# A change to a kernel

A Trainium2 kernel in Tile. Each change is traced through the code before it is run; then its result is given, and at the end why.

## The inputs

From the reference program:

~~~python
D_MODEL = 1024
BATCH = 1
SEQ = 1024
DEPTH = 1
CHUNK = 64
HEAD_DIM = 64
M_HEADS = 4
R_HEADS = 6
W_HEADS = 6
M_WIDTH = M_HEADS * HEAD_DIM
R_WIDTH = R_HEADS * HEAD_DIM
W_WIDTH = W_HEADS * HEAD_DIM
MIX_WIDTH = M_WIDTH + R_WIDTH + W_WIDTH
CONV_WIDTH = 4
W_LORA = 64
A_LORA = 64
G_LORA = 128
D_FF = -(-8 * D_MODEL // (3 * 256)) * 256
M_COLS = 4 * M_WIDTH + 2 * M_HEADS
R_COLS = 4 * R_WIDTH
W_COLS = 3 * W_WIDTH + W_LORA + A_LORA + G_LORA
P_COLS = M_COLS + R_COLS + W_COLS
RMS_EPS = 1e-6
HEAD_LN_EPS = 1e-5
RWKV_LN_EPS = 64e-5
ROPE_BASE = 10000.0
M_INIT = -1e30
kernel_name = "hybrid_mlstm_retention_rwkv7_trunk"
_first_inputs = setup_inputs
_narrow_inputs = setup_inputs
~~~

The reference program's inputs, by name, type and shape:

~~~text
x: float32 [1, 1024, 1024]
w_in: float32 [1, 1024, 3976]
ln1_g: float32 [1, 1024]
ln2_g: float32 [1, 1024]
lnf_g: float32 [1024]
m_conv: float32 [1, 4, 512]
m_b_i: float32 [1, 4]
m_b_f: float32 [1, 4]
m_ln_g: float32 [1, 256]
rw_mu: float32 [1, 1408]
rw_w0: float32 [1, 384]
rw_w_up: float32 [1, 64, 384]
rw_a0: float32 [1, 384]
rw_a_up: float32 [1, 64, 384]
rw_g_up: float32 [1, 128, 384]
rw_k_k: float32 [1, 384]
rw_k_a: float32 [1, 384]
rw_r_k: float32 [1, 384]
rw_ln_g: float32 [1, 384]
rw_ln_b: float32 [1, 384]
w_out: float32 [1, 1024, 1024]
w_gate: float32 [1, 1024, 2816]
w_up: float32 [1, 1024, 2816]
w_down: float32 [1, 2816, 1024]
~~~

## The kernel

This version passes the check below. Parts that the changes do not touch are left out, as marked.

~~~python
# ... lines 1 to 5 stand in the diff
import concourse.tile as tile
from concourse import mybir
from concourse._compat import with_exitstack
F32 = mybir.dt.float32
F32R = mybir.dt.float32r
AF = mybir.ActivationFunctionType
ALU = mybir.AluOpType
AX = mybir.AxisListType
PSUM = bass.MemoryType.PSUM
DRAM = bass.MemoryType.DRAM
P = 128
T = 1024
D = 1024
HF = 512
KT = 8
# ... lines 21 to 27 left out
VEC = {}
# ... lines 29 to 36 left out
CST = {}
_n = 0
for _name, _w in (
    ("ident", 128), ("bones", 128), ("ind", 2), ("mask_k", 64), ("mask_r", 64), ("reset", 128), ("causal", 128), ("center", 128),
# ... lines 41 to 46 left out
def trunk_kernel(ctx: ExitStack, tc: tile.TileContext, a: dict, out: bass.AP):
    nc = tc.nc
    V, S, G, PE, SY = nc.vector, nc.scalar, nc.gpsimd, nc.tensor, nc.sync
    const = ctx.enter_context(tc.tile_pool(name="const", bufs=1))
    act = ctx.enter_context(tc.tile_pool(name="act", bufs=4))
    dram = ctx.enter_context(tc.tile_pool(name="dram", bufs=1, space=DRAM))
    WRAW, WHL = 3, 4
# ... lines 54 to 64 left out
    vec = const.tile([P, NVEC], F32, name="vec")
    SY.dma_start(out=vec, in_=a["vec"])
    def vc(name, i=0):
        lo = VEC[name][0] + i
        return vec[:, lo:lo + 1]
    def cc(name):
        lo, hi = CST[name]
        return cst[:, lo:hi]
    def split_hi(hi, src, scale=1.0):
        S.activation(hi, src, AF.Copy, scale=scale)
    def split_lo(lo, src, hi, eng=None):
        (eng or V).tensor_tensor(lo, src, hi.bitcast(F32), ALU.subtract)
# ... lines 77 to 80 left out
        SY.dma_start(out=raw, in_=src)
        return raw
    def w_split(raw, eng=None):
        hi, lo = (w_tile(*raw.shape[1:], n, F32R, WHL) for n in ("whi", "wlo"))
        split_hi(hi, raw)
        split_lo(lo, raw, hi, eng)
        return [(hi[:, j, :], lo[:, j, :]) for j in range(hi.shape[1])]
# ... lines 88 to 90 left out
        return split_parts([w_part(src[:, k:k + 4]) for k in (0, 4)], eng)
    def three(ps, w, xh, xl, ks=range(KT)):
        for k in ks:
# ... lines 94 to 101 stand in the diff
        live = [[0.0, None, g] for g in gens + sharing]
        holder = None
        while live:
            ready = [math.inf if (holder and s is not holder and s[2] in sharing) else
# ... lines 106 to 112 stand in the diff
                live.remove(s)
            elif isinstance(got, str):
                s[0], s[1] = clock[0], got
            else:
                clock[0] += got[0]
                s[0], s[1] = clock[0] + got[1], None
# ... lines 119 to 125 stand in the diff
            for j, s in enumerate(acc):
                PE.matmul(ps[:, t:t + 1], lhsT=s[:, t * P:(t + 1) * P], rhs=ones1, start=(j == 0), stop=(j == len(acc) - 1))
        ms = pool.tile([P, KT], F32, name="ms", tag=f"ms{tag}")
        V.tensor_scalar(ms[:, :ntt], ps[:, :ntt], 1.0 / D, RMS_EPS, ALU.mult, ALU.add)
        G.tensor_tensor(dst[:, :ntt], ms[:, :ntt], neghalf[:, :ntt], ALU.pow)
    def rms_expand(ps, rstd, t0, n):
        for t in range(n):
            PE.matmul(ps[:, t * P:(t + 1) * P], lhsT=rstd[:, t0 + t:t0 + t + 1].broadcast_to([P, P]),
                      rhs=ident, start=True, stop=True)
    two = (0, 1)
    ym_dram = [dram.tile([HF, 256], F32, name=f"ym_dram{h}", tag=f"ym_dram{h}") for h in two]
    yw_dram = [dram.tile([2, P, HF], F32, name=f"yw_dram{h}", tag=f"yw_dram{h}") for h in two]
    gate_dram = [dram.tile([6, P, HF], F32, name=f"gate_dram{h}", tag=f"gate_dram{h}") for h in two]
    add_dram = [dram.tile([3, P, HF], F32, name=f"add_dram{h}", tag=f"add_dram{h}") for h in two]
    mqk_dram = [dram.tile([4, P, HF], F32, name=f"mqk_dram{h}", tag=f"mqk_dram{h}") for h in two]
    v_dram = [dram.tile([HF, 2048], F32, name=f"v_dram{h}", tag=f"v_dram{h}") for h in two]
    GT = const.tile([P, 2, KT, 4], F32, name="GT")
    rstd = const.tile([P, KT], F32, name="rstd_x")
    rdec = const.tile([P, KT, 6], F32, name="rdec")
    rhalf = const.tile([P, KT], F32, name="rhalf")
    RS = const.tile([P, T], F32, name="RS")
    def rows_of(q):
        return slice(q * 64, (q + 1) * 64)
    big = ctx.enter_context(tc.tile_pool(name="big", bufs=2))
    ph1 = ctx.enter_context(ExitStack())
# ... lines 151 to 158 stand in the diff
            return t[:, 0:HF]
        n = int(np.prod(shape[1:]))
        v = t[:shape[0], 0:n]
# ... lines 162 to 166 left out
    xh, xl = zip(*([act.tile([P, KT, HF], F32R, name="act", tag="act") for _ in two] for _ in two))
    raw = [big.tile([P, KT, HF], F32, name="x_raw", tag="E") for _ in two]
    cst = const.tile([P, NCST], F32, name="cst")
    def load_x(h, k, n=2):
        SY.dma_start(out=raw[h][:, k:k + n], in_=a["xT"][:, k:k + n, h * HF:(h + 1) * HF])
# ... lines 172 to 180 left out
    SY.dma_start(out=cst, in_=a["cst"])
    first += [w_cm(2), [sb.tile([P, KT, P], F32, name="first_w", tag="kb")]]
    SY.dma_start(out=first[2][0], in_=a["w_cm"][5])
    for k in (0, 2, 4, 6):
        load_x(1, k)
# ... lines 186 to 191 stand in the diff
    V.tensor_scalar(omu, vec[:, VEC["mu"][0]:VEC["mu"][1]], -1.0, 1.0, ALU.mult, ALU.add)
    hka = const.tile([P, 3], F32, name="hka")
    V.tensor_scalar(hka, vec[:, VEC["k_a"][0]:VEC["k_a"][1]], 0.5, None, ALU.mult)
    oka = const.tile([P, 3], F32, name="oka")
    V.tensor_scalar(oka, vec[:, VEC["k_a"][0]:VEC["k_a"][1]], -0.5, 1.0, ALU.mult, ALU.add)
    hw0 = const.tile([P, 3], F32, name="hw0")
    V.tensor_scalar(hw0, vec[:, VEC["w0"][0]:VEC["w0"][1]], 0.5, None, ALU.mult)
    ha0 = const.tile([P, 3], F32, name="ha0")
    V.tensor_scalar(ha0, vec[:, VEC["a0"][0]:VEC["a0"][1]], 0.5, None, ALU.mult)
    up = sb.tile([P, 384], F32, name="up", tag="up")
    SY.dma_start(out=up, in_=a["wa_up"])
    sums = [[tmp(name="sqa") for _ in two] for _ in two]
    def split_x(h, k):
        xt, hi = raw[h][:, k, :], xh[h][:, k, :]
        S.activation(hi, xt, AF.Copy, scale=vc("ln1_g", k))
        V.scalar_tensor_tensor(xl[h][:, k, :], in0=xt, scalar=vc("ln1_g", k), in1=hi.bitcast(F32),
                               op0=ALU.mult, op1=ALU.subtract)
    def square_x(h, k):
        xt, acc = raw[h][:, k, :], sums[h][k % 2]
        sq = tmp(name="sq") if k > 1 else acc
        S.activation(sq, xt, AF.Square)
# ... lines 213 to 226 left out
    def scale_x():
        h = len(scaled)
        scaled.append(h)
        rms_stats(sb, sums[h], 4, "a", rstd[:, 4 * h:4 * h + 4])
        ps = misc_tile()
        rms_expand(ps, rstd, 4 * h, 4)
        S.copy(out=RS[:, h * HF:(h + 1) * HF], in_=ps)
        if h:
            G.tensor_scalar(rhalf, rstd, 0.5, None, ALU.mult)
            G.tensor_tensor(rdec, rstd.unsqueeze(2).broadcast_to([P, KT, 6]),
                            cc("kdec").unsqueeze(1).broadcast_to([P, KT, 6]), ALU.mult)
# ... lines 238 to 245 left out
    w_hi, w_lo = (sb.tile([P, KT, P], F32R, name="first_hl", tag="X", bufs=2) for _ in two)
# ... lines 247 to 249 left out
    def proj(*tiles, ws=None, between=iter(())):
        ws = ws or [load_w(a["w_cm"][idx], V) for idx, _ in tiles]
        for h in range(2):
            for (idx, done), w in zip(tiles, ws):
                ps = acc_tile()
                for ks in QUARTERS:
                    three(ps, w, xh[h], xl[h], ks)
                    next(between, None)
                    if ks.stop < KT:
                        yield PART, 0.0, True
                done(h, ps)
                yield (PART, 0.0, True) if h == 0 or w is not ws[-1] else (PART, 0.0)
# ... lines 262 to 265 left out
    carries = sb.tile([P, 11], F32, name="carry", tag="carry")
# ... lines 267 to 287 left out
    def rwkv_proj():
        rp = lambda: tmp((P, HF + 1), "rp")
        tiles = [shift_mix(0, rp, lambda: sb.tile([P, HF], F32, name="wa", tag="wa", bufs=2), take_wa)]
        for i in range(3):
# ... lines 292 to 299 left out
            if i == 0:
                yield from proj(*tiles[:3], ws=first, between=x_steps())
                tiles = tiles[3:]
            for tile_ in tiles:
# ... lines 304 to 309 stand in the diff
            for h in range(2):
                yield f"rkv{i}{h}"
                if i:
                    yield f"chain{i - 1}{h}"
                yield from rwkv_half(i, h, *(rkv[n, i, h] for n in "rkv"))
    def rwkv_half(i, h, r, k, v):
        ch = slice(i * P, (i + 1) * P)
        pa = misc_tile()
        PE.matmul(pa, lhsT=up[64:128, ch], rhs=wa[h][64:128, :], start=True, stop=True)
        pw = misc_tile()
        PE.matmul(pw, lhsT=up[0:64, ch], rhs=wa[h][0:64, :], start=True, stop=True)
        th = tmp(name="th")
        S.activation(th, pa, AF.Tanh, scale=0.5, bias=ha0[:, i:i + 1])
        kk = tmp(name="kk")
        S.activation(kk, k, AF.Copy, scale=vc("k_k", i))
        t1 = tmp(name="t1")
        S.activation(t1, kk, AF.Square)
        pn = misc_tile()
        for t in range(4):
            PE.matmul(pn[:, 2 * t:2 * t + 2], lhsT=t1[:, t * P:(t + 1) * P], rhs=cc("ind"), start=True, stop=True)
# ... lines 330 to 336 stand in the diff
        pb = misc_tile()
        PE.matmul(pb, lhsT=cc("bones"), rhs=t1, start=True, stop=True)
        V.tensor_tensor(t1, pb, v, ALU.mult)
        S.activation(t1, t1, AF.Identity, bias=vc("ln_b", i))
        SY.dma_start(out=add_dram[h][i], in_=t1)
        X = sb.tile([P, 8, 2, 64], F32, name="X", tag="X", bufs=2)
        pt = misc_tile()
        for t in range(4):
            PE.matmul(pt[:, t * P:(t + 1) * P], lhsT=v[:, t * P:(t + 1) * P], rhs=cc("center"), start=True, stop=True)
        p4 = pt.rearrange("p (t q d) -> p t q d", t=4, q=2)
        S.copy(out=X[64:128, 1::2, 0, :], in_=p4[64:128, :, 0, :])
        S.copy(out=X[0:64, 0::2, 1, :], in_=p4[0:64, :, 1, :])
        S.copy(out=X[64:128, 0::2, 0, :], in_=p4[0:64, :, 0, :])
        S.copy(out=X[0:64, 1::2, 1, :], in_=p4[64:128, :, 1, :])
        cs = tmp(name="cs")
        S.activation(cs, pw, AF.Tanh, scale=0.5, bias=hw0[:, i:i + 1])
        V.tensor_scalar(cs, cs, 0.5, 0.5, ALU.mult, ALU.add)
        for z in (slice(z, z + P) for z in range(0, HF, P)):
            V.tensor_tensor_scan(cs[:, z], data0=cc("reset"), data1=cs[:, z], initial=0.0, op0=ALU.mult, op1=ALU.add)
        er = tmp((P, 8, 65), "er")
        G.memset(er[:, :, 0:1], 1.0)
        S.activation(er[:, :, 1:65], c3(cs), AF.Exp, scale=-EDEC)
        ek = cs
# ... lines 360 to 366 stand in the diff
                PE.matmul(pe[rows_of(q), t * P:(t + 1) * P],
                          lhsT=rn[:, 2 * t + q:2 * t + q + 1].broadcast_to([P, 64]), rhs=ident,
                          start=True, stop=True)
# ... lines 370 to 423 stand in the diff
            for h in range(2):
                yield f"ab{i}{h}"
                E, ab_d = hv_E[i, h]
                MN = sb.tile([P, 32, 32], F32, name="MN", tag="MN")
                R = sb.tile([P, 8, 32], F32, name="R", tag="R")
# ... lines 429 to 435 stand in the diff
                V.tensor_tensor(MN[:, 1:30:2], MN[:, 1:30:2], tv, ALU.add)
                for u in range(1, 31, 2):
                    n, w = (u + 4) // 4, 31 - u
                    tv = sb.tile([P, 256], F32, name="rt", tag="tq", bufs=2)[:, 0:2 * n * w].rearrange("p (s j t) -> p s j t", j=2, t=w)
                    V.tensor_tensor(tv, R[:, 0:n, u:u + 2].unsqueeze(3).broadcast_to([P, n, 2, w]),
                                    MN[:, u:u + 2, u + 1:32].unsqueeze(1).broadcast_to([P, n, 2, w]), ALU.mult)
                    for j in range(2):
                        V.tensor_tensor(R[:, 0:n, u + 1:32], R[:, 0:n, u + 1:32], tv[:, :, j], ALU.add)
                yield 0.0, INV
                r_d = dram.tile([2, 2, 8, 32, 32], F32, name="r_d", tag=f"r_d{i}{h}")
                rf = R.rearrange("p s t -> p (s t)")
                for g in range(4):
                    G.memset(rf[lane(g), g::36], 1.0)
                SY.dma_start(out=r_d.rearrange("b q c (j g) t -> g (b q c) j t", g=4), in_=R)
# ... lines 450 to 475 stand in the diff
    def rwkv_chain_pair(i):
        st = None
        for h in range(2):
            yield f"inv{i}{h}"
            yield f"prep{i}{h}"
            E, X, dl = (hv[i, h][n] for n in ("E", "X", "dl"))
            for c in range(8):
                if c == 7 and h == 0:
                    yield f"prep{i}1"
                if c % 4 == 0:
                    if len(yws) > 1:
                        yield f"out{len(yws) - 2}"
                    yw = sb.tile([P, 4, 64], F32, name="yw", tag="yw", bufs=2)
                    var = sb.tile([P, 4], F32, name="yvar", tag="yvar", bufs=2)
                first, last = h == 0 and c == 0, h == 1 and c == 7
                if first:
                    st = sb.tile([P, 64], F32, name="st", tag="st", bufs=2)
                    G.memset(st, 0.0)
# ... lines 494 to 540 stand in the diff
        yield "gate"
        for i in range(3):
            for h in range(2):
                yield f"prep{i}{h}"
                for b in range(2):
                    n = 4 * i + 2 * h + b
                    sl = slice(b * 256, b * 256 + 256)
                    gate = lambda: sb.tile([P, 256], F32, name="gate", tag="gate", bufs=2)
# ... lines 549 to 554 left out
                    yield f"yw{n}"
                    if i == 2:
                        yield f"proj{h}"
                    yw = yws[n]
                    pt = misc_tile()[:, 0:256]
                    for c in range(4):
                        for q in range(2):
                            o = rows_of(1 - q)
                            PE.matmul(pt[rows_of(q), c * 64:(c + 1) * 64], lhsT=yw[o, c, :], rhs=ident[o, o], start=True, stop=True)
                    signal(f"out{n}", 0.5)
                    V.tensor_tensor(gl, gl, pt, ALU.mult)
                    V.tensor_tensor(gl, gl, add, ALU.add)
                    if i < 2:
                        SY.dma_start(out=yw_dram[h][i][:, sl], in_=gl)
                    else:
# ... lines 570 to 576 stand in the diff
        def take(h, s):
            S.activation(s, s, AF.Tanh, scale=0.5)
            V.tensor_scalar(s, s, 0.5, 0.5, ALU.mult, ALU.add)
# ... lines 580 to 586 left out
        yield from proj(shift_mix(1, lambda: etmp(HF + 1, "gp"), lambda: etmp(name="sgl"), take))
        signal("gate", 5.0)
        yield 5.0, 0.0
    def mlstm_proj(j):
        carry = sb.tile([P, 3], F32, name="carry3", tag="carry3", bufs=2)
# ... lines 592 to 610 left out
        yield from proj((11 + j, conv))
    def tok_proj(g, ts=range(KT)):
        n = 264 if g == 0 else 256
        vh = {0: (0, 4), 5: (0, 4), 6: (0, 2)}.get(g)
        gc = {1: slice(0, 256), 6: slice(128, 256), 7: slice(0, 256)}.get(g)
        nv = vh[1] if vh else 0
        w = []
        for part in [w_part(a[f"w_tm{g}"][:, k:k + 2]) for k in range(0, KT, 2)]:
            if nv:
                heads = part[:, :, 0:64 * nv].rearrange("p k (h d) -> p k h d", d=64)
                mean = sb.tile([P, 2, nv], F32, name="wmean", tag="wmean", bufs=2)
                V.tensor_reduce(mean, heads, AX.X, ALU.add)
                V.tensor_scalar(mean, mean, 1.0 / 64, None, ALU.mult)
                G.tensor_tensor(heads, heads, mean.unsqueeze(3).broadcast_to([P, 2, nv, 64]), ALU.subtract)
            w += w_split(part, V)
        for t in ts:
# ... lines 627 to 648 stand in the diff
                                           in1=cs[:, 1, x:x + 1, :].broadcast_to([P, 4, 32]), op0=ALU.mult, op1=ALU.mult)
                G.tensor_tensor(v4, v4, b4, ALU.add)
            elif vh:
                h0 = 4 * (g - 5)
                V.tensor_tensor(vt[:, 0:64 * nv].rearrange("p (h d) -> p h d", d=64),
                                o[:, 0:64 * nv].rearrange("p (h d) -> p h d", d=64),
                                rdec[:, t, h0:h0 + nv].unsqueeze(2).broadcast_to([P, nv, 64]), ALU.mult)
            if gc:
                S.activation(vt[:, gc], o[:, gc], AF.Tanh, scale=rhalf[:, t:t + 1])
                G.tensor_scalar(vt[:, gc], vt[:, gc], 0.5, 0.5, ALU.mult, ALU.add)
                if g > 1:
# ... lines 660 to 672 stand in the diff
        G.memset(ones, 1.0)
        pt = misc_tile()
        for w in range(2):
            PE.transpose(out=pt[0:32, w * P:(w + 1) * P], in_=GT[:, w].rearrange("p c h -> p (c h)"), identity=ident)
        V.tensor_scalar(gi, pt[0:32, 0:P], vc("b_i")[0:32], None, ALU.add)
        V.tensor_scalar(gf, pt[0:32, P:2 * P], vc("b_f")[0:32], None, ALU.add)
        V.scalar_tensor_tensor(t0, in0=gf, scalar=-1.0, in1=gf, op0=ALU.mult, op1=ALU.min)
        S.activation(t0, t0, AF.Exp)
        S.activation(t0, t0, AF.Ln, bias=1.0)
        V.scalar_tensor_tensor(t0, in0=gf, scalar=0.0, in1=t0, op0=ALU.min, op1=ALU.subtract)
        V.tensor_tensor_scan(gf, data0=ones, data1=t0, initial=0.0, op0=ALU.mult, op1=ALU.add)
        V.tensor_tensor(gg, gi, gf, ALU.subtract)
        V.tensor_tensor_scan(t1, data0=ones, data1=gg, initial=M_INIT, op0=ALU.mult, op1=ALU.max)
        bl_d = dram.tile([2, 32], F32, name="bl_d", tag="bl_d")
        SY.dma_start(out=bl_d[0].unsqueeze(1), in_=t1[:, P - 1:P])
        SY.dma_start(out=bl_d[1].unsqueeze(1), in_=gf[:, P - 1:P])
        m2 = at.tile([4, 2, 8], F32, name="m2", tag="m2")
        for w in range(2):
            SY.dma_start(out=m2[:, w], in_=bl_d[w].rearrange("(c h) -> h c", h=4))
        mp = at.tile([4, 9], F32, name="mp4", tag="mp4")
# ... lines 693 to 695 left out
        SY.dma_start(out=mp_d.rearrange("(c h) -> h c", h=4), in_=mp[:, 0:8])
        mpl = at.tile([32, 1], F32, name="mpl", tag="mpl")
        SY.dma_start(out=mpl, in_=mp_d.unsqueeze(1))
        V.tensor_scalar(t1, t1, mpl, None, ALU.max)
        ng = at.tile([32, 1], F32, name="ngl", tag="ngl")
        V.tensor_scalar(ng, t1[:, P - 1:P], -1.0, None, ALU.mult)
        g_d = dram.tile([32, P], F32, name="g_d", tag="g_d")
        SY.dma_start(out=g_d, in_=t1)
        V.tensor_tensor(gf, gf, t1, ALU.add)
        S.activation(gf, gf, AF.Exp, scale=-1.0)
        S.activation(gi, t1, AF.Exp, scale=-1.0, bias=mpl)
        S.activation(t0, gg, AF.Exp, bias=ng)
        V.tensor_scalar(t0, t0, 0.125, None, ALU.mult)
        dec = at.tile([32, 1], F32, name="dec", tag="dec")
        S.activation(dec, mpl, AF.Exp, bias=ng)
        d_d = dram.tile([32], F32, name="d_d", tag="d_d")
        SY.dma_start(out=d_d.unsqueeze(1), in_=dec)
        decr = at.tile([P, 8, 2], F32, name="decr", tag="decr")
        dfull = at.tile([P, 32], F32, name="dfull", tag="dfull")
        SY.dma_start(out=dfull, in_=d_d.unsqueeze(0).broadcast_to([P, 32]))
        dv = dfull.rearrange("r (c p q) -> r q c p", q=2, p=2)
        for q in range(2):
            S.copy(out=decr[rows_of(q)], in_=dv[rows_of(q), q])
        tok = at.tile([P, 4, 8, 4], F32, name="gtok", tag="gtok")
        pt = misc_tile()
        for w, z in enumerate((gg, gf, gi, t0)):
            PE.transpose(out=pt[:, w * 32:(w + 1) * 32], in_=z, identity=ident[0:32, 0:32])
        S.copy(out=tok, in_=pt[:, 0:P].rearrange("p (w c h) -> p w c h", w=4, c=8))
        mg.update(g_d=g_d, decr=decr, gs=tok[:, 0], emr=tok[:, 1], iw=tok[:, 2], sw=tok[:, 3])
    CS, RR = {}, {}
    def head_norm(y, n, eps, sq, gate):
        S.activation(sq, y, AF.Square)
        var = sb.tile([P, 8], F32, name="var", tag="var", bufs=2)[:, 0:n]
        V.tensor_reduce(var, sq, AX.X, ALU.add)
        norm_factor(y, var, n, eps)
        G.tensor_tensor(y, y, gate, ALU.mult)
    def norm_factor(y, var, n, eps):
        V.tensor_scalar(var, var, 1.0 / 64, eps, ALU.mult, ALU.add)
        G.tensor_tensor(var, var, neghalf[:, 0:n], ALU.pow)
        G.tensor_tensor(y, y, var.unsqueeze(2).broadcast_to([P, n, 64]), ALU.mult)
    def chunk_of(c):
        return c // 4, slice((c % 4) * P, (c % 4) * P + P)
    def mlstm_load(c):
        h2, sl = chunk_of(c)
        qT, kT = (a_tile("mq", 256).rearrange("p (k t) -> p k t", k=2) for _ in two)
        for z, k0 in ((qT, 0), (kT, 2)):
            SY.dma_start(out=z, in_=mqk_dram[h2][k0:k0 + 2, :, sl].rearrange("k p t -> p k t"))
        MV = a_tile("MV", 260).rearrange("p (h d) -> p h d", h=4)
        G.memset(MV[:, :, 64:65], 1.0)
        SY.dma_start(out=MV[:, :, 0:64], in_=v_dram[h2][sl, 0:256].rearrange("p (h d) -> p h d", d=64))
# ... lines 746 to 755 left out
    def mlstm_chunk(c, qT, kT, MV, ws):
        h2, sl = chunk_of(c)
        og = a_tile("og", 256)
        SY.dma_start(out=og, in_=v_dram[h2][sl, 256:512])
        hh = a_tile("hh", 260).rearrange("p (h d) -> p h d", h=4)
        scores = [misc_tile() for _ in two]
        for p in range(2):
            for q, pss in enumerate(scores):
                rows = rows_of(q)
                PE.matmul(pss[:, p * P:(p + 1) * P], lhsT=kT[rows, p, :], rhs=qT[rows, p, :], start=True, stop=True)
        for q, pss in enumerate(scores):
            rows = rows_of(q)
# ... lines 768 to 803 left out
    def mlstm_finish(c, hh, og):
        h2, sl = chunk_of(c)
        y = hh[:, :, 0:64]
        dn = at.tile([P, 4], F32, name="dn", tag="dn", bufs=2)
        V.scalar_tensor_tensor(dn, in0=hh[:, :, 64], scalar=-1.0, in1=hh[:, :, 64], op0=ALU.mult, op1=ALU.max)
# ... lines 809 to 811 left out
        head_norm(y, 4, 1e-5, a_tile("ysq", 256).rearrange("p (h d) -> p h d", d=64), og.rearrange("p (h d) -> p h d", d=64))
        SY.dma_start(out=ym_dram[h2][sl].rearrange("p (h d) -> p h d", d=64), in_=y)
    def ret_load(c):
        h2, sl = chunk_of(c)
        tiles = []
# ... lines 817 to 821 left out
    def ret_chunk(c, qt, kt, RV):
        h2, sl = chunk_of(c)
# ... lines 824 to 834 left out
        for p in range(3):
            for q, pss in enumerate(scores):
                rows = rows_of(q)
                PE.matmul(pss[:, p * P:(p + 1) * P], lhsT=kT[rows, p, :], rhs=qT[rows, p, :], start=True, stop=True)
        for q, pss in enumerate(scores):
            rows = rows_of(q)
# ... lines 841 to 845 left out
            if c:
                for p in range(3):
                    PE.matmul(p3[:, p, :], lhsT=qT[rows, p, :], rhs=RR["t"][rows, p, :], start=(p == 0), stop=False,
                              skip_group_check=True)
            for p in range(3):
                hd = 2 * p + q
                PE.matmul(p3[:, p, :], lhsT=sw[:, p, :], rhs=RV[:, hd * 64:hd * 64 + 64], start=(c == 0), stop=True,
                          skip_group_check=True)
# ... lines 854 to 869 left out
    def ret_finish(c, y):
        h2, sl = chunk_of(c)
        rg = a_tile("rg").rearrange("p (h d) -> p h d", d=64)
        SY.dma_start(out=rg, in_=v_dram[h2][sl, 1664:2048].rearrange("p (h d) -> p h d", d=64))
        head_norm(y, 6, 1e-5, a_tile("ysq").rearrange("p (h d) -> p h d", d=64), rg)
    def ret_store(c, y):
        h2, sl = chunk_of(c)
        yh, yl = yT[h2]
        pt = misc_tile()
# ... lines 879 to 885 left out
    def norms():
        for h in range(2):
# ... lines 888 to 890 left out
            for t in range(0, 4, 2):
# ... lines 892 to 894 left out
                for k in range(2):
                    pt = misc_tile()[:, 0:256]
                    for j in range(2):
                        PE.transpose(out=pt[:, j * P:(j + 1) * P], in_=ym[:, j, k * P:(k + 1) * P], identity=ident)
                    sl = slice(t * P, (t + 2) * P)
                    S.activation(yh[:, k, sl], pt, AF.Copy, scale=vc("m_ln_g", k))
                    V.scalar_tensor_tensor(yl[:, k, sl], in0=pt, scalar=vc("m_ln_g", k), in1=yh[:, k, sl].bitcast(F32),
                                           op0=ALU.mult, op1=ALU.subtract)
                yield 0.4, MIX
            for i in range(2):
                yield f"out{4 * i + 2 * h + 1}"
                yw = tmp(name="ywt")
                SY.dma_start(out=yw, in_=yw_dram[h][i])
                split_hi(yh[:, 5 + i], yw)
                split_lo(yl[:, 5 + i], yw, yh[:, 5 + i])
            yield f"out{9 + 2 * h}"
            yield f"ret{h}"
            signal(f"normed{h}", 2.0)
    def out_tile(h, d, w, between=iter(())):
        x = x2[h]
        ps = acc_tile()
        for ks in QUARTERS:
            three(ps, w, *yT[h], ks)
            next(between, None)
            yield
        V.tensor_tensor(x[:, d, :], x[:, d, :], ps, ALU.add)
        SY.dma_start(out=x2_dram[h][d], in_=x[:, d, :])
        if d == 0:
            sqa2.append(etmp(name="sqa2"))
            S.activation(sqa2[h], x[:, d, :], AF.Square)
        else:
            sq = etmp(name="sq2")
            S.activation(sq, x[:, d, :], AF.Square)
            G.tensor_tensor(sqa2[h], sqa2[h], sq, ALU.add)
        S.activation(x[:, d, :], x[:, d, :], AF.Copy, scale=vc("ln2_g", d))
    def load_residual(h):
        x2.append(big.tile([P, KT, HF], F32, name=f"x2_{h}", tag="E"))
        for d in range(KT):
            SY.dma_start(out=x2[h][:, d, :], in_=a["xT"][:, d, h * HF:(h + 1) * HF])
    def out_proj():
        yield "normed0"
        load_residual(0)
        for d in range(KT):
            w = load_w(a["w_out"][d])
            for n, _ in enumerate(out_tile(0, d, w)):
                if n < 3:
                    yield PART, 0.0, True
            yield PART, 0.0
        yield "normed1"
    def second_norm(h, after=1):
        for _ in range(after):
            yield
        rs = const.tile([P, 4], F32, name=f"rs{h}", tag=f"rs{h}")
        rms_stats(const, [sqa2[h]], 4, f"b{h}", rs)
# ... lines 949 to 952 left out
        S.copy(out=RS[:, h * HF:(h + 1) * HF], in_=pr)
    def fillers():
        yield from rwkv_gate()
        yield from tok_proj(0)
        for j in range(4):
            yield from mlstm_proj(j)
        mlstm_gates()
        yield from tok_proj(1)
        signal("qkv_m", 5.0)
        for g in range(2, 5):
            yield from tok_proj(g)
        for h in range(2):
            for g in range(5, 8):
                yield from tok_proj(g, range(4 * h, 4 * h + 4))
                if g == 6:
                    signal(f"qkv_r{h}", 5.0)
# ... lines 969 to 976 stand in the diff
            yield start
            args, before = load(ts.start), None
            yield 0.0, 6.0
            for t in ts:
# ... lines 981 to 983 left out
                yield cost, ATT
# ... lines 985 to 989 left out
                yield 0.0, NORM
                before = y
                if t % 4 == 3:
                    if store:
                        yield 0.0, ATT
# ... lines 995 to 1001 left out
    with ExitStack() as ph3:
        sb = ph3.enter_context(tc.tile_pool(name="sb3", bufs=1, reuse_waits="tile"))
# ... lines 1004 to 1008 left out
        def split(n, ks, src):
            hi, lo = op[n]
            split_hi(hi[:, ks, :], src)
            split_lo(lo[:, ks, :], src, hi[:, ks, :])
# ... lines 1013 to 1031 left out
        hi0, lo0 = (act.tile([P, KT, HF], F32R, name="act", tag="act") for _ in two)
# ... lines 1033 to 1056 left out
        def product(ps, n, w, start, stop, between=iter(())):
            hi_x, lo_x = op[n]
            for k in range(4):
                hi, lo = w[k]
# ... lines 1061 to 1089 left out
        def wino(j, m):
# ... lines 1091 to 1118 left out
            st = state.setdefault(j, {})
# ... lines 1120 to 1127 left out
            def mult(n, w):
                if n == order[0]:
                    if m == 0:
                        st["work"] = big.tile([P, KT, HF], F32, name="work", tag="E")
# ... lines 1132 to 1179 left out
        def take(h, g, parts=None):
# ... lines 1181 to 1184 left out
            hi, lo = ah[h, "t", g]
# ... lines 1186 to 1216 left out
                    box["ps"] = chain_tile()
# ... lines 1218 to 1253 left out
        last = len(items)
# ... lines 1255 to 1279 left out
def _constants():
    f = np.float32
    c = np.zeros((P, NCST), f)
    def put(name, val):
        lo, hi = CST[name]
# ... lines 1285 to 1302 left out
    rot = np.concatenate([cos, cos, -sin, sin], axis=1).reshape(KT, P, P).transpose(1, 0, 2)
    return c, np.ascontiguousarray(rot, f)
def _layout(inp):
# ... lines 1306 to 1327 left out
    def put(name, val):
        lo, hi = VEC[name]
        vec[:, lo:hi] = val
    col = lambda v: v.reshape(-1, P).T
# ... lines 1332 to 1359 left out
~~~

## The check

Each version is built for the chip and then run in the instruction-level simulator with its race detector on. The run must end, and the outputs must be finite and agree with the reference within bounds. A version can fail by a data race, a semaphore race, a deadlock, NaN or inf, wrong values, a read of memory that it has not written, or a refusal by the build. The simulator fills memory that was never written with NaN and refuses most reads of bytes that still belong to an earlier tile. Tile gives a tile its slot at its first write; tiles of one tag take their slots in the order in which the code first writes them, while other ready work may be reordered; a deadlock over slots is found when the kernel is built.

## Change 1, to the kernel above

~~~diff
--- before.py
+++ after.py
@@ -1,5 +1,5 @@
 import math
-from contextlib import ExitStack
+from contextlib import ExitStack, nullcontext
 from itertools import chain
 import numpy as np
 import concourse.bass as bass
@@ -94,8 +94,9 @@
             hi, lo = w[k]
             PE.matmul(ps, lhsT=hi, rhs=xh[:, k, :], start=(k == 0), stop=False)
             PE.matmul(ps, lhsT=hi, rhs=xl[:, k, :], start=False, stop=False)
-            PE.matmul(ps, lhsT=lo, rhs=xh[:, k, :], start=False, stop=(k == KT - 1))
-    clock, events = [0.0], {}
+            dense[0] = PE.matmul(ps, lhsT=lo, rhs=xh[:, k, :], start=False, stop=(k == KT - 1)).ins
+    clock, events = [10.0], {}
+    dense = [None]
     def signal(name, after=0.0):
         events[name] = clock[0] + after
     def weave(gens, sharing):
@@ -106,7 +107,8 @@
                      max(s[0], events.get(s[1], math.inf)) if s[1] else s[0] for s in live]
             clock[0] = max(clock[0], min(ready))
             s = next(s for s, r in zip(live, ready) if r <= clock[0])
-            got = next(s[2], None)
+            with nullcontext() if s[2] in sharing or dense[0] is None else tc.issue_after(dense[0]):
+                got = next(s[2], None)
             if s is holder:
                 holder = None
             if got is None:
@@ -119,7 +121,7 @@
                 if len(got) == 3:
                     holder = s
     QUARTERS = (range(0, 2), range(2, 4), range(4, 6), range(6, 8))
-    PART = 6 * 0.214
+    PART, TOK = 6 * 0.23, 12 * 0.47e-3
     def rms_stats(pool, acc, ntt, tag, dst):
         ps = misc_tile()
         for t in range(ntt):
@@ -151,8 +153,7 @@
     sb = ph1.enter_context(tc.tile_pool(name="sb", bufs=1, reuse_waits="tile"))
     at = ph1.enter_context(tc.tile_pool(name="at", bufs=1, reuse_waits="tile"))
     NT = 9
-    LAT = 0.93
-    CHAIN, INV, ATT, NORM, MIX = 3.51, 20.16, 3.09, 3.26, 1.28
+    LAT, CHAIN, INV, ATT, NORM, MIX = (1.4, 1.7), 2.4, 30.0, 4.0, 4.0, 1.6
     def tmp(shape=None, name="t"):
         t = sb.tile([P, 520], F32, name=name, tag="t", bufs=NT)
         if shape is None:
@@ -186,6 +187,9 @@
     ident = cc("ident")
     neghalf = const.tile([P, 16], F32, name="neghalf")
     G.memset(neghalf, -0.5)
+    ident2 = const.tile([P, 64], F32, name="ident2")
+    for q in two:
+        G.tensor_copy(ident2[rows_of(q)], ident[rows_of(q), rows_of(q)])
     ones1 = const.tile([P, 1], F32, name="ones1")
     S.activation(ones1, neghalf[:, 0:1], AF.Copy, scale=-2.0)
     omu = const.tile([P, 11], F32, name="omu")
@@ -304,6 +308,8 @@
                 yield from proj(tile_)
             tiles = []
     c3 = lambda z: z.rearrange("p (c t) -> p c t", t=64)
+    kap = lambda q: slice(256 + 128 * q, 320 + 128 * q)
+    rcp = lambda q: slice(320 + 128 * q, 384 + 128 * q)
     hv, hv_E = {}, {}
     def rwkv_prep():
         for i in range(3):
@@ -330,7 +336,7 @@
         rn = sb.tile([P, 8], F32, name="rn", tag="rn")
         V.tensor_scalar(rn, pn[:, 0:8], 1e-24, None, ALU.max)
         G.tensor_tensor(rn, rn, neghalf[:, 0:8], ALU.pow)
-        yield 0.9, 3.0
+        yield 2.6, 4.0
         S.activation(t1, th, AF.Identity, scale=hka[:, i:i + 1], bias=oka[:, i:i + 1])
         V.tensor_tensor(k, k, t1, ALU.mult)
         V.scalar_tensor_tensor(t1, in0=r, scalar=vc("r_k", i), in1=k, op0=ALU.mult, op1=ALU.mult)
@@ -360,7 +366,7 @@
         S.activation(ek, cs, AF.Exp, scale=EDEC)
         if h:
             signal(f"taken{i}", 3.0)
-        yield 2.6, 5.0
+        yield 2.0, 6.0
         pe = misc_tile()
         for t in range(4):
             for q in range(2):
@@ -370,54 +376,57 @@
         V.tensor_tensor(kk, kk, pe, ALU.mult)
         V.tensor_scalar(th, th, -0.5, -0.5, ALU.mult, ALU.add)
         V.tensor_tensor(th, th, kk, ALU.mult)
-        E = big.tile([P, 8, 2, 256], F32, name="E", tag="E")
+        E = big.tile([P, 8, 512], F32, name="E", tag="E")
         kb = sb.tile([P, 8, 2, 64], F32, name="kb", tag="kb")
         for q in range(2):
             rows = rows_of(q)
             V.tensor_tensor(kb[rows, :, q, :], c3(th)[rows], c3(ek)[rows], ALU.mult)
             V.tensor_tensor(kb[rows, :, 1 - q, :], c3(k)[rows], c3(ek)[rows], ALU.mult)
-            V.tensor_tensor(E[rows, :, q, 128:192], c3(kk)[rows], er[rows, :, 0:64], ALU.mult)
-            G.tensor_tensor(E[rows, :, q, 192:256], c3(r)[rows], er[rows, :, 1:65], ALU.mult)
-        yield 0.9, 5.5
+            V.tensor_tensor(E[rows, :, kap(q)], c3(kk)[rows], er[rows, :, 0:64], ALU.mult)
+            G.tensor_tensor(E[rows, :, rcp(q)], c3(r)[rows], er[rows, :, 1:65], ALU.mult)
+        yield 1.2, 7.0
         for c0 in range(0, 8, 4):
             grams = [misc_tile().rearrange("p (c x) -> p c x", c=4) for _ in two]
+            prev = None
             for c in range(4):
                 for q, g4 in enumerate(grams):
                     rows = rows_of(q)
-                    PE.matmul(g4[:, c, :], lhsT=kb[rows, c0 + c, :, :].rearrange("p a t -> p (a t)"),
-                              rhs=E[rows, c0 + c, q, 128:256], start=True, stop=True)
+                    with tc.issue_after(prev.ins) if prev else nullcontext():
+                        prev = PE.matmul(g4[:, c, :], lhsT=kb[rows, c0 + c, :, :].rearrange("p a t -> p (a t)"),
+                                         rhs=E[rows, c0 + c, 256 + 128 * q:384 + 128 * q], start=True, stop=True)
             for q, g4 in enumerate(grams):
                 rows, orow = rows_of(q), rows_of(1 - q)
                 cs4 = slice(c0, c0 + 4)
                 msk = cc("mask_k").unsqueeze(1).broadcast_to([P, 4, 64])
-                V.tensor_tensor(E[orow, cs4, q, 192:256], g4[rows, :, 0:64], msk[rows], ALU.mult)
-                V.tensor_tensor(E[orow, cs4, q, 128:192], g4[orow, :, 0:64], msk[orow], ALU.mult)
-                V.tensor_tensor(E[:, cs4, q, 64:128], g4[:, :, 64:128],
+                V.tensor_tensor(E[orow, cs4, rcp(q)], g4[rows, :, 0:64], msk[rows], ALU.mult)
+                V.tensor_tensor(E[orow, cs4, kap(q)], g4[orow, :, 0:64], msk[orow], ALU.mult)
+                V.tensor_tensor(E[:, cs4, 64 + 64 * q:128 + 64 * q], g4[:, :, 64:128],
                                 cc("mask_r").unsqueeze(1).broadcast_to([P, 4, 64]), ALU.mult)
         dl = sb.tile([P, 8], F32, name="dl", tag="dl", bufs=3)
         G.tensor_copy(dl, er[:, :, 64])
         inv = rwkv_inverse_issue(i, h, E)
         hv_E[i, h] = E, inv
         signal(f"ab{i}{h}", 3.0)
-        yield 3.4, 3.0
+        yield 2.2, 4.0
         V.tensor_tensor(kb, kb, er[:, :, 64:65].unsqueeze(3).broadcast_to([P, 8, 2, 64]), ALU.mult)
         for c0 in range(0, 8, 4):
             pt = misc_tile()
             for c in range(4):
                 PE.transpose(out=pt[:, c * P:(c + 1) * P], in_=kb[:, c0 + c, :, :].rearrange("p a t -> p (a t)"),
                              identity=ident)
-            S.copy(out=E[:, c0:c0 + 4, :, 0:64], in_=pt.rearrange("p (c q d) -> p c q d", c=4, q=2))
+            S.copy(out=E[:, c0:c0 + 4, 0:384].rearrange("p c (q x) -> p c q x", q=2)[:, :, :, 0:64],
+                   in_=pt.rearrange("p (c q d) -> p c q d", c=4, q=2))
         hv[i, h] = dict(E=E, X=X, dl=dl)
         signal(f"prep{i}{h}", 1.0)
-        yield 0.9, 1.0
+        yield 1.0, 1.0
     blk = lambda q, b: slice((1 - q) * 64 + b * 32, (1 - q) * 64 + b * 32 + 32)
-    col = lambda b: slice(192 + b * 32, 224 + b * 32)
+    col = lambda q, b: slice(320 + 128 * q + b * 32, 352 + 128 * q + b * 32)
     lane = lambda g: slice(32 * g, 32 * g + 32)
     def rwkv_inverse_issue(i, h, E):
         ab_d = dram.tile([2, 2, 8, 32, 32], F32, name="ab_d", tag=f"ab_d{i}{h}")
         for q in range(2):
             for b in range(2):
-                SY.dma_start(out=ab_d[b, q].rearrange("c s t -> s c t"), in_=E[blk(q, b), :, q, col(b)])
+                SY.dma_start(out=ab_d[b, q].rearrange("c s t -> s c t"), in_=E[blk(q, b), :, col(q, b)])
         return ab_d
     def rwkv_inverse():
         for i in range(3):
@@ -429,7 +438,7 @@
                 SY.dma_start(out=MN, in_=ab_d.rearrange("b q c s t -> (b q c) (s t)").unsqueeze(0).broadcast_to([4, 32, 1024]))
                 for g in range(4):
                     S.copy(out=R[lane(g)], in_=MN[lane(g), g::4, :])
-                yield 0.0, 8.0
+                yield 0.0, 11.0
                 mf = MN.rearrange("p s t -> p (s t)")
                 tv = ev.tile([P, 516], F32, name="rt", tag="ev")[:, 0:480].rearrange("p (s t) -> p s t", t=32)
                 V.tensor_tensor(tv, mf[:, 34:34 + 15 * 66:66].unsqueeze(2).broadcast_to([P, 15, 32]), MN[:, 2:31:2], ALU.mult)
@@ -450,26 +459,26 @@
                 T11, Q = (sb.tile([P, 8, 32], F32, name="tq", tag="tq", bufs=2) for _ in two)
                 for q in range(2):
                     for b in range(2):
-                        SY.dma_start(out=E[blk(q, b), :, q, col(b)], in_=r_d[b, q].rearrange("c s t -> s c t"))
-                yield 0.0, 7.5
+                        SY.dma_start(out=E[blk(q, b), :, col(q, b)], in_=r_d[b, q].rearrange("c s t -> s c t"))
+                yield 0.0, 9.0
                 for q in range(2):
-                    V.transpose(out=T11[blk(q, 0)], in_=E[blk(q, 0), :, q, col(0)])
+                    V.transpose(out=T11[blk(q, 0)], in_=E[blk(q, 0), :, col(q, 0)])
                 pqr = misc_tile()
                 q3, r3 = (pqr[:, z:z + 256].rearrange("p (c t) -> p c t", c=8) for z in (0, 256))
                 for c in range(8):
                     for q in range(2):
-                        PE.matmul(q3[blk(q, 1), c, :], lhsT=E[blk(q, 0), c, q, col(1)], rhs=T11[blk(q, 0), c, :],
+                        PE.matmul(q3[blk(q, 1), c, :], lhsT=E[blk(q, 0), c, col(q, 1)], rhs=T11[blk(q, 0), c, :],
                                   start=True, stop=True)
                 for q in range(2):
                     S.copy(out=Q[blk(q, 1)], in_=q3[blk(q, 1)])
                 for c in range(8):
                     for q in range(2):
-                        PE.matmul(r3[blk(q, 0), c, :], lhsT=Q[blk(q, 1), c, :], rhs=E[blk(q, 1), c, q, col(1)],
+                        PE.matmul(r3[blk(q, 0), c, :], lhsT=Q[blk(q, 1), c, :], rhs=E[blk(q, 1), c, col(q, 1)],
                                   start=True, stop=True)
                 for q in range(2):
-                    S.copy(out=E[blk(q, 0), :, q, col(1)], in_=r3[blk(q, 0)])
+                    S.copy(out=E[blk(q, 0), :, col(q, 1)], in_=r3[blk(q, 0)])
                 signal(f"inv{i}{h}", 2.5)
-                yield 0.9, 3.0
+                yield 1.7, 3.0
     def rwkv_chain():
         for i in range(3):
             yield from rwkv_chain_pair(i)
@@ -494,47 +503,56 @@
                     for q in range(2):
                         G.memset(X[rows_of(q), 0, q, :], 0.0)
                 chn = chain_tile()
+                both = lambda q: slice(128 + 64 * q, 192 + 64 * q)
                 pm = sb.tile([P, 64], F32, name="pm", tag="pm", bufs=2)
                 for q in range(2):
-                    PE.matmul(chn[rows_of(1 - q), 0:64], lhsT=E[:, c, q, 128:192], rhs=X[:, c, q, :],
+                    PE.matmul(chn[rows_of(1 - q), 0:64], lhsT=E[:, c, kap(q)], rhs=X[:, c, q, :],
                               start=True, stop=True, skip_group_check=True)
                 S.copy(out=pm, in_=chn[:, 0:64])
-                yield 0.2, LAT
+                if not last:
+                    dg = sb.tile([P, 64], F32, name="dg", tag="dg", bufs=2)
+                    G.tensor_scalar(dg, ident2, dl[:, c:c + 1], None, ALU.mult)
+                yield 0.4, LAT[0]
                 for q in range(2):
-                    PE.matmul(chn[rows_of(q), 64:128], lhsT=E[rows_of(1 - q), c, q, 192:256], rhs=pm[rows_of(1 - q), :],
+                    PE.matmul(chn[rows_of(q), 64:128], lhsT=E[rows_of(1 - q), c, rcp(q)], rhs=pm[rows_of(1 - q), :],
                               start=False, stop=True, skip_group_check=True)
                 for q in range(2):
                     d, o = rows_of(q), rows_of(1 - q)
-                    PE.matmul(chn[o, 192:256], lhsT=E[d, c, q, 192:256], rhs=st[d, :], start=False, stop=False,
+                    PE.matmul(chn[o, both(q)], lhsT=E[d, c, rcp(q)], rhs=st[d, :], start=False, stop=False,
                               skip_group_check=True)
+                    if not last:
+                        PE.matmul(chn[d, both(q)], lhsT=dg[d, :], rhs=st[d, :], start=False, stop=False,
+                                  skip_group_check=True)
                 S.copy(out=X[0:64, c, 0, :], in_=chn[0:64, 64:128])
                 S.copy(out=X[64:128, c, 1, :], in_=chn[64:128, 64:128])
-                yield 0.2, LAT
+                yield 0.5, LAT[1]
                 for q in range(2):
-                    if not last:
-                        PE.matmul(chn[rows_of(q), 128:192], lhsT=E[:, c, q, 0:64], rhs=X[:, c, q, :], start=False, stop=True,
-                                  skip_group_check=True)
-                for q in range(2):
-                    PE.matmul(chn[rows_of(1 - q), 192:256], lhsT=E[:, c, q, 64:128], rhs=X[:, c, q, :], start=False, stop=True,
-                              skip_group_check=True)
+                    o = rows_of(1 - q)
+                    if last:
+                        PE.matmul(chn[o, both(q)], lhsT=E[:, c, 64 + 64 * q:128 + 64 * q], rhs=X[:, c, q, :], start=False,
+                                  stop=True, skip_group_check=True)
+                    else:
+                        PE.matmul(chn[:, both(q)], lhsT=E[:, c, 128 * q:128 * q + 128], rhs=X[:, c, q, :], start=False,
+                                  stop=True, skip_group_check=True)
                 if not last:
                     nX, n = (X, c + 1) if c < 7 else (hv[i, 1]["X"], 0)
                     nst = sb.tile([P, 64], F32, name="st", tag="st", bufs=2)
                     for q in range(2):
                         d = rows_of(q)
-                        V.scalar_tensor_tensor(nX[d, n, q, :], in0=st[d, :], scalar=dl[d, c:c + 1],
-                                               in1=chn[d, 128:192], op0=ALU.mult, op1=ALU.add)
+                        S.copy(out=nX[d, n, q, :], in_=chn[d, both(q)])
                         G.tensor_copy(nst[d, :], nX[d, n, q, :])
-                S.copy(out=yw[:, c % 4, :], in_=chn[:, 192:256])
-                S.activation(sb.tile([P, 64], F32, name="ysq", tag="ysq"), chn[:, 192:256], AF.Square,
-                             accum_out=var[:, c % 4:c % 4 + 1])
+                for q in range(2):
+                    o = rows_of(1 - q)
+                    V.tensor_copy(yw[o, c % 4, :], chn[o, both(q)])
+                    S.activation(sb.tile([P, 64], F32, name="ysq", tag="ysq")[o, :], chn[o, both(q)], AF.Square,
+                                 accum_out=var[o, c % 4:c % 4 + 1])
                 if not last:
                     st = nst
                 if c % 4 == 3:
                     norm_factor(yw, var, 4, 64e-5)
                     signal(f"yw{len(yws)}", 8.0)
                     yws.append(yw)
-                yield 0.4, CHAIN
+                yield 0.35, CHAIN
             signal(f"chain{i}{h}", 1.0)
     yws = []
     def rwkv_out():
@@ -570,7 +588,7 @@
                         yh, yl = yT[h]
                         split_hi(yh[:, 7, sl], gl)
                         split_lo(yl[:, 7, sl], gl, yh[:, 7, sl])
-                    yield 0.9, 0.0
+                    yield 0.7, 0.0
     def rwkv_gate():
         gup = a_tile("gup")
         SY.dma_start(out=gup, in_=a["g_up"])
@@ -627,22 +645,25 @@
             ps = acc_tile()
             o = ps[:, 0:n]
             h, sl = chunk_of(t)
+            if g in (2, 3, 4):
+                rot = at.tile([P, P], F32, name="rot", tag="rot", bufs=2)
+                SY.dma_start(out=rot, in_=a["rot"][:, t, :])
             for k in range(KT):
                 PE.matmul(o, lhsT=xh[h][:, k, sl], rhs=w[k][0], start=(k == 0), stop=False)
                 PE.matmul(o, lhsT=xh[h][:, k, sl], rhs=w[k][1], start=False, stop=False)
-                PE.matmul(o, lhsT=xl[h][:, k, sl], rhs=w[k][0], start=False, stop=(k == KT - 1))
+                dense[0] = PE.matmul(o, lhsT=xl[h][:, k, sl], rhs=w[k][0], start=False, stop=(k == KT - 1)).ins
                 if k == 3:
-                    yield 12 * 0.42e-3 * n, 0.0, True
+                    yield TOK * n, 0.0, True
             vt = etmp(256, "vt")
             if g == 0:
                 S.activation(vt, o[:, 0:256], AF.Copy, scale=rstd[:, t:t + 1])
                 S.activation(GT[:, :, t, :], o[:, 256:264].rearrange("p (w h) -> p w h", h=4), AF.Copy, scale=rstd[:, t:t + 1])
             elif g in (2, 3, 4):
                 v4, o4 = (z.rearrange("p (h x d) -> p h x d", x=2, d=32) for z in (vt, o))
-                cs = rot[:, t, :].rearrange("p (w x d) -> p w x d", w=2, x=2)
+                cs = rot.rearrange("p (w x d) -> p w x d", w=2, x=2)
                 b4 = etmp(256, "vb").rearrange("p (h x d) -> p h x d", x=2, d=32)
                 V.scalar_tensor_tensor(vt.rearrange("p (h d) -> p h d", d=64), in0=o.rearrange("p (h d) -> p h d", d=64),
-                                       scalar=rstd[:, t:t + 1], in1=rot[:, t:t + 1, 0:64].broadcast_to([P, 4, 64]),
+                                       scalar=rstd[:, t:t + 1], in1=rot[:, 0:64].unsqueeze(1).broadcast_to([P, 4, 64]),
                                        op0=ALU.mult, op1=ALU.mult)
                 for x in range(2):
                     V.scalar_tensor_tensor(b4[:, :, x, :], in0=o4[:, :, 1 - x, :], scalar=rstd[:, t:t + 1],
@@ -660,13 +681,11 @@
                     V.scalar_tensor_tensor(vt[:, gc], in0=o[:, gc], scalar=rstd[:, t:t + 1], in1=vt[:, gc],
                                            op0=ALU.mult, op1=ALU.mult)
             SY.dma_start(out=v_dram[h][sl, 256 * g:256 * g + 256], in_=vt)
-            cost = 12 * 0.42e-3 * n
+            cost = TOK * n
             yield (cost, 0.0, True) if t < ts.stop - 1 else (cost, 0.0)
     mg = {}
     def a_tile(name, n=384, parts=P):
         return at.tile([P, 384], F32, name=name, tag="a", bufs=11)[0:parts, 0:n]
-    rot = at.tile([P, KT, P], F32, name="rot", tag="rot")
-    SY.dma_start(out=rot, in_=a["rot"])
     def mlstm_gates():
         lanes = [a_tile("gl", parts=32).rearrange("p (n t) -> p n t", n=3) for _ in two]
         ones, gi, gf, t0, t1, gg = (lanes[n // 3][:, n % 3] for n in range(6))
@@ -969,8 +988,8 @@
             yT.append([act.tile([P, KT, HF], F32R, name="act", tag="act") for _ in two])
             signal(f"proj{h}", 5.0)
     def attention():
-        mlstm = ("mlstm", 2.6, mlstm_load, mlstm_chunk, mlstm_finish, None)
-        ret = ("ret", 4.0, ret_load, ret_chunk, ret_finish, ret_store)
+        mlstm = ("mlstm", 4.2, mlstm_load, mlstm_chunk, mlstm_finish, None)
+        ret = ("ret", 5.0, ret_load, ret_chunk, ret_finish, ret_store)
         for (name, cost, load, chunk, finish, store), start, ts in (
             (mlstm, "qkv_m", range(KT)), (ret, "qkv_r0", range(4)), (ret, "qkv_r1", range(4, KT)),
         ):
~~~

### Trace

1. The hunks, in order.
- Import: adds `nullcontext`.
- `three`: stores the last matmul's `.ins` in `dense[0]`; `clock` starts at 10.0.
- `weave`: wraps non-sharing generators in `tc.issue_after(dense[0])`.
- Constants: `PART`, `TOK`, `LAT` as a pair, and other estimates.
- `ident2`: a new [128, 64] const tile written by GpSimd.
- `kap`, `rcp`: new column maps; `E` becomes [P, 8, 512], tag "E".
- Grams: the matmuls are chained by `prev`; masked results and the `kb` transposes go to new columns.
- Inverse: `col(q, b)` gets a q argument.
- Chain: new `dg` (sb, 2 slots), `both(q)` columns of `chn`, two diagonal matmuls, merged final matmuls, ScalarE state copies, evacuation in halves.
- `tok_proj`: `rot` is loaded per tile (2 slots); the resident `rot` goes.

2. Names. Is `dense` bound before `three` uses it? `three` is a closure, and `dense = [None]` stands directly after it, before any call. `rot` is assigned under `if g in (2, 3, 4)` and read only under the same condition. `LAT` is indexed as `LAT[0]` and `LAT[1]` in the printed chain. `ident2` reads `ident`, which is `cst` after its DMA; both sides start at partition 0 or 64. All are bound before their reads.

3. Space. `E` stays 8 × 512 × 4 = 16384 bytes per partition. The old `rot` took 8 × 128 × 4 = 4096; the new one takes 2 × 512 = 1024. `ident2` adds 256 and `dg` adds 2 × 256 = 512. The net is a fall of 2304 bytes.

4. The column map of `E`.
- kap(0) = 256:320, rcp(0) = 320:384, kap(1) = 384:448, rcp(1) = 448:512.
- The gram rhs `256 + 128 * q:384 + 128 * q` covers kap and rcp of q.
- Masked readout: 64:128 for q=0, 128:192 for q=1.
- Transposes: 0:384 viewed as two groups of 192, first 64 of each, so 0:64 and 192:256.
- col(0,0) = 320:352, col(0,1) = 352:384, col(1,1) = 480:512, all inside rcp(q).

No ranges collide, and 0:512 is full once the preparation ends.

5. Does the merged lhsT put each half on the right partitions? For q=0, 0:128 is [transpose, readout], so partitions 0:64 get the state and 64:128 the output; d is 0:64 and o is 64:128. For q=1, 128:256 is [readout, transpose], so 0:64 gets the output and 64:128 the state; d is 64:128. The halves land correctly.

6. Values of the diagonal. `dg` = `ident2` × `dl[:, c:c + 1]`, so `dg[d, :].T @ st[d, :]` gives dl·st on partitions d. That replaces the VectorE multiply, and `S.copy(out=nX...)` then takes the completed sum. At c=0, h=0, `st` is zero by the memset. At a middle trip (c=3), `st` is the `nst` of c=2. At c=7, h=1, `last` skips `dg`, the final matmul writes only o, and only o is read. The values agree with the former formula.

7. Accumulation bits in `chn`. The two `start=True` matmuls into 0:64 cover quadrants 64–127 (q=0) and 0–63 (q=1), clearing the bank's bits there. The first write to each half of `both(q)` then overwrites: o from `rcp`, d from `dg`. The final 128-partition matmul with `start=False` adds. The Trainium skill on PSUM says a matmul without `first_mm` overwrites where the bit is clear and adds where it is set, so the sums hold in sequential execution.

8. Do the new matmuls meet inside the array? The row tile follows the operand's start partition, the column tile the output's. After `pm`, the K=64 matmuls of one trip are issued into the one bank of `chn` in program order:
- q=0 pm: rows 64, output 0:64, columns 64:128.
- q=1 pm: rows 0, output 64:128.
- q=0 `rcp`/`st`: rows 0, output 64:128, columns 128:192.
- q=0 `dg`: rows 0, output 0:64, columns 128:192.
- q=1 `rcp`/`st`: rows 64, output 0:64, columns 192:256.
- q=1 `dg`: rows 64, output 64:128, columns 192:256.

The q=0 `dg` write and the q=1 `rcp` write are neighbours: row tiles 0 and 64, same bank, same quadrants 0–31 and 32–63. The Trainium skill's PSUM page says two TensorE writes from different row tiles of one tiling mode into one bank × quadrant raise the collision, and that software must synchronize them. Disjoint columns do not help, since the collision is by bank and quadrant.

9. Does anything separate them? Both operate on `chn`, one tile, and both are on TensorE, so they get queue order only; that suffices except across row tiles. No semaphore, other engine or full-height matmul stands between the two lines. The TensorE page says matmuls of different tile positions run concurrently, with starts about 4 ns apart. `dg` is ready early, since GpSimd computes it during the `pm` step, so it gives no reliable gap. `tc.issue_after` adds order, not completion, and the chain passes no such edge between this pair.

10. Was the exposure there before? In the old chain, partitions 0:64 were written by K=64 matmuls only from rows 64, and partitions 64:128 only from rows 0; the old final matmuls span all 128 rows. The old pairs thus differed in quadrant. `scores` and `grams` take separate tiles per q as well. The `dg` matmuls are the first to put the second row tile into each quadrant, on 15 of the 16 trips of each i.

11. Remaining places. The gram chain issues alternating row tiles into two different banks. The `issue_after` edges run from an earlier traced instruction to a later one, as slot order does, so these edges alone close no cycle. `ysq` is written by halves and never read; `var` gets both halves before `norm_factor`. VectorE and ScalarE reads of `chn` are serialized by bank. `rot[:, 0:64].unsqueeze(1)` gives [P, 4, 64] after the broadcast, and `cs[:, 1]` is 64:128, as before.

12. Weighing. Columns, values, names, space and written bits close. The one open fault is the pair in step 8, met at the first chain trip. The doubt is whether the detector counts overlap between row tiles of one engine. The likely first failure is a PSUM bank conflict between the q=0 `dg` matmul and the q=1 `st` matmul.

Verdict before the run: it fails with a data race (chance of passing: 27 in 100).

### Result

The version failed with a data race.

~~~text
PsumBankConflict: PSUM bank conflict (core 0): PE WRITE(chain_1470) and the earlier PE WRITE(chain_1470) both use PSUM bank 6, partitions 0-31, and nothing orders them: the earlier instruction is PE instruction #685 and engine PE is only synchronized with PE instructions through #672. PSUM collision: two Tensor Engine matmuls from different row tiles (stationary operands at SBUF partitions 64 and 0, tiling mode 64x64) write the same PSUM bank quadrant (partitions 0-63 and 0-63) without ordering. The PE array runs different row tiles of one tiling mode concurrently; on trn2 this is NRT error 1004 (PSUM_COLLISION) at 4 or more fp32 columns per matmul and silently wrong sums at 1-2 columns.
Prior Instruction I-1515 :  PE Matmult wait:S[Activation_49]>=141 out=[dt.float32@chain_1470_set+64:[[512, 64], [1, 64]]] in=[dt.float32@pm_1471_set+4096:[[64, 64], [1, 64]], dt.float32@E_693_set+262464:[[4096, 64], [1, 64]]] start_tensor_calc=False stop_tensor_calc=True tile_size=(64, 64) tile_position=(64, 0) 
Current Instruction I-1518 :  PE Matmult out=[dt.float32@chain_1470_set+128:[[512, 64], [1, 64]]] in=[dt.float32@st_1466_set:[[64, 64], [1, 64]], dt.float32@dg_1475_set:[[64, 64], [1, 64]]] start_tensor_calc=False stop_tensor_calc=False tile_size=(64, 64) tile_position=(0, 0) 
~~~

## Trying a fix

Steps 8 to 10 found this fault. Current I-1518 is the q=0 `dg` matmul, position (0, 0); prior I-1515 (#685) is the q=0 `rcp`/`pm` matmul, position (64, 0). Both write partitions 0-63 of `chn`; PE is synchronized only through #672. The diagonal needs full height.

~~~diff
--- before.py
+++ after.py
@@ -188,7 +188,4 @@
     neghalf = const.tile([P, 16], F32, name="neghalf")
     G.memset(neghalf, -0.5)
-    ident2 = const.tile([P, 64], F32, name="ident2")
-    for q in two:
-        G.tensor_copy(ident2[rows_of(q)], ident[rows_of(q), rows_of(q)])
     ones1 = const.tile([P, 1], F32, name="ones1")
     S.activation(ones1, neghalf[:, 0:1], AF.Copy, scale=-2.0)
@@ -511,6 +508,6 @@
                 S.copy(out=pm, in_=chn[:, 0:64])
                 if not last:
-                    dg = sb.tile([P, 64], F32, name="dg", tag="dg", bufs=2)
-                    G.tensor_scalar(dg, ident2, dl[:, c:c + 1], None, ALU.mult)
+                    dg = sb.tile([P, P], F32, name="dg", tag="dg", bufs=2)
+                    G.tensor_scalar(dg, ident, dl[:, c:c + 1], None, ALU.mult)
                 yield 0.4, LAT[0]
                 for q in range(2):
@@ -521,6 +518,8 @@
                     PE.matmul(chn[o, both(q)], lhsT=E[d, c, rcp(q)], rhs=st[d, :], start=False, stop=False,
                               skip_group_check=True)
-                    if not last:
-                        PE.matmul(chn[d, both(q)], lhsT=dg[d, :], rhs=st[d, :], start=False, stop=False,
+                if not last:
+                    for q in range(2):
+                        d = rows_of(q)
+                        PE.matmul(chn[d, both(q)], lhsT=dg[:, d], rhs=st, start=False, stop=False,
                                   skip_group_check=True)
                 S.copy(out=X[0:64, c, 0, :], in_=chn[0:64, 64:128])
~~~

Columns `d` of the full diagonal are zero on the other 64 rows, so the K=128 product is still dl·st on partitions d. Half-height writes to partitions 0-63 then come only from rows 64, those to 64-127 only from rows 0, as in the passing kernel. `dg` grows by 512 bytes and `ident2` frees 256, inside the 2304 saved. The risk is another fault behind this one, such as one between the 128-row and 64-row modes or in the new schedule. Chance of passing: 82 in 100.

The patched version passed the check.

The pass bears out that the half-height `dg` matmuls were the fault; it does not part the reported pair from the other pairs that they form. The patch cures it, since one 64-row tile is left per output half; this was not run on a chip. It gives up `ident2` and the half-height diagonal, and each `dg` matmul now reads both halves of `st`. "The diagonal needs full height" is too strong: a separate bank would also part the row tiles. Grouping the `dg` matmuls after both `st` matmuls was not tested alone.

## Why change 1 failed

The Trainium skill's PSUM page gives the rule: writes from different row tiles of one tiling mode into one bank × quadrant must be ordered by software, and disjoint columns do not help. Before the change each output half had one 64-row tile, so queue order was enough.

A chip would go wrong as well: the page reports measured error 1004 at 4 or more fp32 columns, and here there are 64.

The trace in hindsight. The verdict of a data race was right. Step 8 decided it: its list already holds both matmuls of the reported pair, "rows 64, output 0:64" for the q=0 pm matmul and "rows 0, output 0:64" for the q=0 `dg` matmul.

Step 12 is false on the pair: "between the q=0 `dg` matmul and the q=1 `st` matmul". The checker stopped earlier, at the q=0 pm matmul against the q=0 `dg` matmul. The pair that the trace chose breaks the same rule and is likely a second conflict, which no run reported; the patched version has neither, since its `dg` matmuls span all 128 rows.

Steps 3, 4 and 10 recount correctly: minus 2304 bytes, columns 0:512 full, 15 of 16 trips. The result settles the doubt of step 12: the detector does count row tiles of one engine.

To carry over. When a change adds a matmul with operands of fewer than 128 rows to a PSUM tile, list for each bank quadrant the operand start partitions of every matmul in flight there, from the first in the group and not only the neighbours. Two different row tiles of one tiling mode that write one bank × quadrant need ordering by completion, even on disjoint columns.
